# Start-up loads and engine warm-up, bias staging buffer, and the final-norm tail of the fused block

A Trainium2 kernel in Tile, reviewed for correctness before it was run.

## The reference

~~~python
import math
import jax, jax.numpy as jnp
from jax import lax
import numpy as np
D_MODEL = 2048
BATCH = 1
SEQ = 256
DEPTH = 1
N_MEM = 256
HEAD_DIM = 128
N_ATTN_HEADS = 8
ATTN_WIDTH = N_ATTN_HEADS * HEAD_DIM
CONV_CH = D_MODEL // 2
MIX_WIDTH = ATTN_WIDTH + CONV_CH
IN_WIDTH = 3 * ATTN_WIDTH + 2 * CONV_CH
CONV_K = 31
MOBA_BLOCK = 256
MOBA_TOPK = 3
Q_CHUNK = 64
N_BUCKETS = 32
MAX_DISTANCE = 2048
N_CROSS_HEADS = 4
CROSS_HEAD_DIM = 128
CROSS_WIDTH = N_CROSS_HEADS * CROSS_HEAD_DIM
D_FF = 4 * D_MODEL
EPS = 1e-6
kernel_name = "hybrid_moba_conformer_xattn_block"
def rmsnorm(x, g):
    xf = x.astype(jnp.float32)
    y = xf * lax.rsqrt(jnp.mean(xf * xf, axis=-1, keepdims=True) + EPS)
    return (y * g.astype(jnp.float32)).astype(x.dtype)
def layernorm(x, g, b):
    xf = x.astype(jnp.float32)
    mu = jnp.mean(xf, axis=-1, keepdims=True)
    xc = xf - mu
    var = jnp.mean(xc * xc, axis=-1, keepdims=True)
    y = xc * lax.rsqrt(var + EPS) * g.astype(jnp.float32) + b.astype(jnp.float32)
    return y.astype(x.dtype)
def t5_bucket(dist):
    max_exact = N_BUCKETS // 2
    nf = jnp.maximum(dist, max_exact).astype(jnp.float32)
    large = max_exact + (jnp.log(nf / max_exact) / math.log(MAX_DISTANCE / max_exact)
                         * (N_BUCKETS - max_exact)).astype(jnp.int32)
    large = jnp.minimum(large, N_BUCKETS - 1)
    return jnp.where(dist < max_exact, dist, large)
def moba_attention(q, k, v, dist_bias):
    B, H, S, Dh = q.shape
    nb = -(-S // MOBA_BLOCK)
    pad = nb * MOBA_BLOCK - S
    kp = jnp.pad(k, ((0, 0), (0, 0), (0, pad), (0, 0)))
    vp = jnp.pad(v, ((0, 0), (0, 0), (0, pad), (0, 0)))
    kb = kp.reshape(B, H, nb, MOBA_BLOCK, Dh)
    vb = vp.reshape(B, H, nb, MOBA_BLOCK, Dh)
    kbar = jnp.mean(kb.astype(jnp.float32), axis=3)
    k_eff = min(MOBA_TOPK, nb)
    scale = HEAD_DIM ** -0.5
    bi = jnp.arange(B)[:, None, None, None]
    hi = jnp.arange(H)[None, :, None, None]
    blk_offs = jnp.arange(MOBA_BLOCK)
    def chunk(ci):
        start = ci * Q_CHUNK
        qc = lax.dynamic_slice_in_dim(q, start, Q_CHUNK, axis=2)
        own = start // MOBA_BLOCK
        qpos = start + jnp.arange(Q_CHUNK)
        gate = jnp.einsum('bhqd,bhnd->bhqn', qc.astype(jnp.float32), kbar)
        gate = jnp.where(jnp.arange(nb) < own, gate, -jnp.inf)
        _, idx = lax.top_k(gate, k_eff)
        valid = jnp.arange(k_eff) < own
        ks = kb[bi, hi, idx]
        vs = vb[bi, hi, idx]
        kpos = idx[..., None] * MOBA_BLOCK + blk_offs
        d_sel = jnp.maximum(qpos[:, None, None] - kpos, 0)
        s_sel = (jnp.einsum('bhqd,bhqjkd->bhqjk', qc, ks).astype(jnp.float32) * scale
                 + dist_bias[hi[..., None], d_sel])
        s_sel = jnp.where(valid[:, None], s_sel, -jnp.inf)
        s_sel = s_sel.reshape(B, H, Q_CHUNK, k_eff * MOBA_BLOCK)
        ko = lax.dynamic_slice_in_dim(kp, own * MOBA_BLOCK, MOBA_BLOCK, axis=2)
        vo = lax.dynamic_slice_in_dim(vp, own * MOBA_BLOCK, MOBA_BLOCK, axis=2)
        d_own = qpos[:, None] - (own * MOBA_BLOCK + blk_offs)[None, :]
        s_own = (jnp.einsum('bhqd,bhkd->bhqk', qc, ko).astype(jnp.float32) * scale
                 + dist_bias[:, jnp.maximum(d_own, 0)][None])
        s_own = jnp.where(d_own >= 0, s_own, -jnp.inf)
        p = jax.nn.softmax(jnp.concatenate([s_sel, s_own], axis=-1), axis=-1)
        p_sel = p[..., :k_eff * MOBA_BLOCK].reshape(B, H, Q_CHUNK, k_eff, MOBA_BLOCK)
        p_own = p[..., k_eff * MOBA_BLOCK:]
        out = (jnp.einsum('bhqjk,bhqjkd->bhqd', p_sel.astype(vs.dtype), vs)
               + jnp.einsum('bhqk,bhkd->bhqd', p_own.astype(vo.dtype), vo))
        return out.astype(q.dtype)
    outs = lax.map(chunk, jnp.arange(S // Q_CHUNK))
    return outs.transpose(1, 0, 3, 2, 4).reshape(B, S, H * Dh)
def conformer_conv(u, conv_w, conv_b, ln_g, ln_b):
    val, gt = jnp.split(u, 2, axis=-1)
    h = val * jax.nn.sigmoid(gt)
    h = lax.conv_general_dilated(h, conv_w[:, None, :].astype(h.dtype), window_strides=(1,),
                                 padding=[(CONV_K - 1, 0)],
                                 dimension_numbers=('NWC', 'WIO', 'NWC'),
                                 feature_group_count=CONV_CH) + conv_b
    h = layernorm(h, ln_g, ln_b)
    return jax.nn.silu(h)
def cross_attention(n, m, wq, wk, wv, wo):
    B, S, _ = n.shape
    M = m.shape[1]
    q = (n @ wq).reshape(B, S, N_CROSS_HEADS, CROSS_HEAD_DIM)
    k = (m @ wk).reshape(B, M, N_CROSS_HEADS, CROSS_HEAD_DIM)
    v = (m @ wv).reshape(B, M, N_CROSS_HEADS, CROSS_HEAD_DIM)
    s = jnp.einsum('bshd,bmhd->bhsm', q, k).astype(jnp.float32) * CROSS_HEAD_DIM ** -0.5
    p = jax.nn.softmax(s, axis=-1).astype(v.dtype)
    o = jnp.einsum('bhsm,bmhd->bshd', p, v).reshape(B, S, CROSS_WIDTH)
    return o @ wo
def setup_inputs(seed: int = 0) -> dict:
    key = jax.random.key(seed)
    ks = jax.random.split(key, 24)
    f32 = jnp.float32
    nrm = lambda k, shape, s: jax.random.normal(k, shape, f32) * s
    gain = lambda k, shape: 1.0 + 0.02 * jax.random.normal(k, shape, f32)
    L = DEPTH
    return {
        "x": jax.random.normal(ks[0], (BATCH, SEQ, D_MODEL), f32),
        "mem": jax.random.normal(ks[1], (BATCH, N_MEM, D_MODEL), f32),
        "g_mix": gain(ks[2], (L, D_MODEL)),
        "w_in": nrm(ks[3], (L, D_MODEL, IN_WIDTH), D_MODEL ** -0.5),
        "conv_w": nrm(ks[4], (L, CONV_K, CONV_CH), CONV_K ** -0.5),
        "conv_b": nrm(ks[5], (L, CONV_CH), 0.02),
        "conv_ln_g": gain(ks[6], (L, CONV_CH)),
        "conv_ln_b": nrm(ks[7], (L, CONV_CH), 0.02),
        "w_out": nrm(ks[8], (L, MIX_WIDTH, D_MODEL), MIX_WIDTH ** -0.5),
        "rel_bias": nrm(ks[9], (N_BUCKETS, N_ATTN_HEADS), 0.5),
        "g_cross": gain(ks[10], (L, D_MODEL)),
        "g_mem": gain(ks[11], (L, D_MODEL)),
        "wq_c": nrm(ks[12], (L, D_MODEL, CROSS_WIDTH), D_MODEL ** -0.5),
        "wk_c": nrm(ks[13], (L, D_MODEL, CROSS_WIDTH), D_MODEL ** -0.5),
        "wv_c": nrm(ks[14], (L, D_MODEL, CROSS_WIDTH), D_MODEL ** -0.5),
        "wo_c": nrm(ks[15], (L, CROSS_WIDTH, D_MODEL), CROSS_WIDTH ** -0.5),
        "g_mlp": gain(ks[16], (L, D_MODEL)),
        "w1": nrm(ks[17], (L, D_MODEL, D_FF), D_MODEL ** -0.5),
        "w2": nrm(ks[18], (L, D_FF, D_MODEL), D_FF ** -0.5),
        "g_final": gain(ks[19], (D_MODEL,)),
    }
def reference(x, mem, g_mix, w_in, conv_w, conv_b, conv_ln_g, conv_ln_b, w_out, rel_bias,
              g_cross, g_mem, wq_c, wk_c, wv_c, wo_c, g_mlp, w1, w2, g_final):
    B, S, _ = x.shape
    dist_bias = rel_bias[t5_bucket(jnp.arange(S))].T.astype(jnp.float32)
    def to_heads(t):
        return t.reshape(B, S, N_ATTN_HEADS, HEAD_DIM).transpose(0, 2, 1, 3)
    h = x
    for l in range(DEPTH):
        n = rmsnorm(h, g_mix[l])
        z = n @ w_in[l]
        q, k, v, u = jnp.split(z, [ATTN_WIDTH, 2 * ATTN_WIDTH, 3 * ATTN_WIDTH], axis=-1)
        a = moba_attention(to_heads(q), to_heads(k), to_heads(v), dist_bias)
        c = conformer_conv(u, conv_w[l], conv_b[l], conv_ln_g[l], conv_ln_b[l])
        h = h + jnp.concatenate([a, c], axis=-1) @ w_out[l]
        h = h + cross_attention(rmsnorm(h, g_cross[l]), rmsnorm(mem, g_mem[l]),
                                wq_c[l], wk_c[l], wv_c[l], wo_c[l])
        nm = rmsnorm(h, g_mlp[l])
        h = h + jnp.square(jax.nn.relu(nm @ w1[l])) @ w2[l]
    return rmsnorm(h, g_final)
_drawn_inputs = setup_inputs
def setup_inputs(seed=0):
    import zlib
    import numpy as np
    out = dict(_drawn_inputs(seed))
    spreads = {}
    factors = {'g_mix': 5.311,
     'conv_b': 3.026,
     'conv_ln_g': 5.439,
     'conv_ln_b': 6.724,
     'g_cross': 8.0,
     'g_mem': 8.0,
     'g_mlp': 10.147,
     'g_final': 8.443}
    for name, (base, spread) in spreads.items():
        noise = np.random.default_rng([zlib.crc32(name.encode()), seed]).standard_normal(out[name].shape)
        drawn = base * np.exp(spread * noise) if base else spread * noise
        out[name] = __import__('jax').numpy.asarray(drawn.astype(out[name].dtype))
    for name, factor in factors.items():
        out[name] = (out[name] * factor).astype(out[name].dtype)
    return out
~~~

## The kernel before

This version passed the check below.

~~~python
import math
from contextlib import ExitStack
import concourse.bass as bass
import concourse.tile as tile
from concourse import mybir
from concourse.masks import make_identity
from concourse._compat import with_exitstack
F32 = mybir.dt.float32
F32R = mybir.dt.float32r
AF = mybir.ActivationFunctionType
OP = mybir.AluOpType
AX = mybir.AxisListType
P = 128
T = 256
D = 2048
KT = D // P
CONV_CH = 1024
CONV_K = 31
N_HEADS = 8
N_CROSS = 4
N_BUCKETS = 32
MAX_DISTANCE = 2048
EPS = 1e-6
SCALE = 128 ** -0.5
MASK = -1.0e30
U0, V0, QK0, MK0, MV0, WOUT0, WQ0, WO0, MLP0, NSTEP = 0, 16, 24, 40, 44, 48, 64, 68, 72, 200
G_MIX, G_CROSS, G_MEM, G_MLP, CB, LG, LB, CW = 0, 16, 32, 48, 64, 72, 80, 88
NPAR = CW + 8 * CONV_K
RAW_BUFS = 4
SPLIT_BUFS = 3
AHEAD = 2
WOUT_ORDER = [(0, 0), (1, 0), (2, 0), (0, 1), (1, 1), (2, 1), (3, 0), (3, 1)]
STEP_US = 5.25
ROOM = 128
ACT_SHIFT = {"H0": 16, "H1": 16, "H2": 112, "H3": 112, "L0": 16, "L1": 16, "L2": 112, "L3": 112}
S_SHIFT = {"Ha0": 32, "Ha1": 32, "Hc0": 96, "Hc1": 96, "La0": 32, "La1": 32, "Lc0": 96, "Lc1": 96}
MIX_STEP = 16
def bucket(d):
    half = N_BUCKETS // 2
    if d < half:
        return d
    b = half + int(math.log(d / half) / math.log(MAX_DISTANCE / half) * (N_BUCKETS - half))
    return min(b, N_BUCKETS - 1)
class Metered:
    def __init__(self, eng):
        self.eng, self.at = eng, 0.0
    def __getattr__(self, name):
        op = getattr(self.eng, name)
        def issue(out, *args, **kw):
            self.at += 0.12 + 1.05e-3 * out.free_size()
            return op(out, *args, **kw)
        return issue
class Bank:
    def __init__(self, ap):
        self.ap = ap
        self.begun = False
@with_exitstack
def tile_hybrid_block(ctx: ExitStack, tc: tile.TileContext, xT, memT, w, par, rel, gfin, out):
    nc = tc.nc
    act, dve, pool, pe = nc.scalar, Metered(nc.vector), nc.gpsimd, nc.tensor
    ctx.enter_context(tc.manual_schedule())
    sb = ctx.enter_context(tc.tile_pool(name="sb", bufs=1))
    ps = ctx.enter_context(tc.tile_pool(name="ps", bufs=1, space=bass.MemoryType.PSUM))
    dr = ctx.enter_context(tc.tile_pool(name="dr", bufs=1, space=bass.MemoryType.DRAM))
    count = [0]
    def nm(s):
        count[0] += 1
        return f"{s}_{count[0]}"
    def ring(shape=(P, 512)):
        return sb.tile(list(shape), F32, tag="ring", name=nm("ring"), bufs=7)
    def small():
        return sb.tile([P, 16], F32, tag="small", name=nm("small"), bufs=4)
    def bank(tag):
        return Bank(ps.tile([P, 512], F32, tag=tag, name=nm(tag), bufs={"mm": 4, "cv": 2, "sm": 2}[tag]))
    def mm(bk, o, lhsT, rhs, stop):
        pe.matmul(o, lhsT=lhsT, rhs=rhs, start=not bk.begun, stop=stop, skip_group_check=True)
        bk.begun = True
    def mm3(bk, o, a, b, stop):
        mm(bk, o, a[0], b[0], False)
        mm(bk, o, a[0], b[1], False)
        mm(bk, o, a[1], b[0], stop)
    ident = sb.tile([P, P], F32, name="ident")
    ones = sb.tile([P, P], F32, name="ones")
    part = sb.tile([P, NPAR], F32, name="part")
    rr = sb.tile([P, 16], F32, name="rr")
    def col(base, i):
        return part[:, base + i:base + i + 1]
    hT = [sb.tile([P, 4, T], F32, tag=f"hT{g}", name=f"hT{g}") for g in range(4)]
    raw, wh, wl = {}, {}, {}
    def load(j):
        if j < NSTEP:
            raw[j] = sb.tile([P, 2048], F32, tag="raw", name=f"raw{j}", bufs=RAW_BUFS)
            if j:
                nc.sync.dma_start(raw[j], w[j])
    nc.sync.dma_start(part[:, 0:CB], par[:, 0:CB])
    load(0)
    for i in range(4):
        nc.sync.dma_start(hT[0][:, i, :], xT[:, i, :])
        nc.sync.dma_start(raw[0][:, i * 512:(i + 1) * 512], w[0, :, i * 512:(i + 1) * 512])
    for g in range(1, 4):
        nc.sync.dma_start(hT[g], xT[:, 4 * g:4 * g + 4, :])
        load(g)
    nc.sync.dma_start(part[:, CB:], par[:, CB:])
    relt = sb.tile([8, N_BUCKETS], F32, name="relt")
    nc.sync.dma_start(relt, rel)
    make_identity(nc, ident)
    pool.memset(ones, 1.0)
    hooks = {}
    def at(place, j, fn, frac=0):
        hooks.setdefault((place, j), []).append((frac, fn))
    def run_hooks(place, j):
        for _, fn in hooks.pop((place, j), []):
            fn()
    def split_tiles(j):
        wh[j] = sb.tile([P, 2048], F32R, tag="wh", name=f"wh{j}", bufs=SPLIT_BUFS)
        wl[j] = sb.tile([P, 2048], F32R, tag="wl", name=f"wl{j}", bufs=SPLIT_BUFS)
    def split_high(j):
        if j < NSTEP:
            split_tiles(j)
            act.activation(wh[j], raw[j], AF.Copy)
    def on_pool(j):
        return 8 <= j < WOUT0 and j % 7 == 4
    def split_low(j):
        if j < NSTEP:
            if on_pool(j):
                for i in range(4):
                    s = slice(i * 512, (i + 1) * 512)
                    pool.tensor_sub(wl[j][:, s], raw[j][:, s], wh[j].bitcast(F32)[:, s])
            else:
                dve.tensor_sub(wl[j], raw[j], wh[j].bitcast(F32))
    act_tiles = {}
    def shifted(tag, shift, name=None):
        t = sb.tile([P, 4 * T + ROOM], F32R, tag=tag, name=nm(name or tag))
        return t[:, shift:shift + 4 * T].rearrange("p (a b) -> p a b", a=4)
    def new_act(g):
        act_tiles[g] = tuple(shifted(f"act{x}{g}", ACT_SHIFT[f"{x}{g}"]) for x in "HL")
    def split_act(g, src, gain, i):
        hi, lo = act_tiles[g]
        c = col(gain, 4 * g + i)
        act.activation(hi[:, i, :], src[:, i, :], AF.Copy, scale=c)
        dve.scalar_tensor_tensor(lo[:, i, :], src[:, i, :], c, hi.bitcast(F32)[:, i, :],
                                 op0=OP.mult, op1=OP.subtract)
    def split_act_group(g, src, gain):
        new_act(g)
        for i in range(4):
            split_act(g, src, gain, i)
    def act_pair(kt):
        hi, lo = act_tiles[kt // 4]
        return hi[:, kt % 4, :], lo[:, kt % 4, :]
    class Stats:
        def __init__(self, n, eps):
            self.n, self.eps, self.acc = n, eps, None
        def add(self, src, eng):
            if self.acc is None:
                self.acc = sb.tile([P, 2, T], F32, tag="acc512", name=nm("acc512"))
                act.activation(self.acc, src, AF.Square)
            else:
                sq = ring((P, 2, T))
                act.activation(sq, src, AF.Square)
                eng.tensor_tensor(self.acc, self.acc, sq, op=OP.add)
        def group(self, src, eng):
            self.add(src[:, 0:2, :], eng)
            self.add(src[:, 2:4, :], eng)
        def fold(self):
            dve.tensor_tensor(self.acc[:, 0, :], self.acc[:, 0, :], self.acc[:, 1, :], op=OP.add)
        def totals(self):
            bk = bank("sm")
            for t in range(2):
                mm(bk, bk.ap[:, t:t + 1], self.acc[:, 0, t * P:(t + 1) * P], ones[:, 0:1], True)
            self.tot = bk.ap
        def chain(self, r):
            rsqrt(self.tot[:, 0:2], r, 2, self.n, self.eps)
    def rsqrt(tot, r, k, n, eps):
        s = small()
        v, y, a = s[:, 0:k], s[:, k:2 * k], s[:, 2 * k:3 * k]
        dve.tensor_scalar(v, tot, 1.0 / n, eps, op0=OP.mult, op1=OP.add)
        act.activation(y, v, AF.Sqrt)
        dve.reciprocal(y, y)
        dve.tensor_tensor(a, v, y, op=OP.mult)
        dve.tensor_tensor(a, a, y, op=OP.mult)
        dve.tensor_scalar(a, a, -0.5, 1.5, op0=OP.mult, op1=OP.add)
        dve.tensor_tensor(r, y, a, op=OP.mult)
    def spread(r):
        bk = bank("sm")
        for t in range(2):
            pe.transpose(bk.ap[:, t * P:(t + 1) * P], r[:, t:t + 1].to_broadcast([P, P]), ident)
        rb = sb.tile([P, T], F32, tag="Rb", name=nm("Rb"), bufs=2)
        act.copy(rb, bk.ap[:, :T])
        return rb
    def twice(rb):
        return rb.unsqueeze(1).to_broadcast([P, 2, T])
    def pair(ap):
        return ap.rearrange("p (a b) -> p a b", a=2)
    r_x, r_m, r_ln, r_1, r_2, rs_1 = (rr[:, 2 * i:2 * i + 2] for i in range(6))
    dram_rev = dr.tile([8, P * 383], F32, name="dram_rev")
    bias = sb.tile([P, 8, T], F32, tag="acc0", name="bias")
    def make_bias():
        rev = ring((8, 512))
        pool.memset(rev[:, 0:384], MASK)
        d = 0
        while d < T:
            e = d
            while e + 1 < T and bucket(e + 1) == bucket(d):
                e += 1
            b = bucket(d)
            pool.tensor_copy(rev[:, 255 - e:256 - d], relt[:, b:b + 1].to_broadcast([8, e - d + 1]))
            d = e + 1
        return rev
    def spread_bias():
        act.dma_start(dram_rev.rearrange("h (p j) -> h p j", p=P),
                      rev[:, 0:383].unsqueeze(1).to_broadcast([8, P, 383]))
    def load_bias():
        nc.sync.dma_start(bias, bass.AP(tensor=dram_rev.tensor, offset=dram_rev.offset + 127,
                                        ap=[[382, P], [P * 383, 8], [1, T]]))
    pe_units = {}
    def weight_stationary(j, banks, kg, acts, kts=4, cols=512, last=None):
        units = []
        nf = cols // P
        for i in range(kts):
            def unit(i=i):
                for m in range(nf):
                    s = slice(i * cols + m * P, i * cols + (m + 1) * P)
                    bk = banks[m // 2]
                    mm3(bk, bk.ap[:, (m % 2) * T:(m % 2 + 1) * T], (wh[j][:, s], wl[j][:, s]),
                        acts(kg * 4 + i), last and i == kts - 1)
            units.append(unit)
        return units
    def act_stationary(j, banks, kg, acts, last, ts=(0, 1), kts=4):
        units = []
        for i in range(kts):
            def unit(i=i):
                hi, lo = acts(kg * 4 + i)
                for t in ts:
                    s = slice(t * P, (t + 1) * P)
                    c = slice(i * 512, (i + 1) * 512)
                    mm3(banks[t], banks[t].ap, (hi[:, s], lo[:, s]), (wh[j][:, c], wl[j][:, c]),
                        last and i == kts - 1)
            units.append(unit)
        return units
    def block(j0, n, kind, acts, evac, place="pre", lag=0, tag="mm"):
        banks = []
        def open_banks():
            banks.extend([bank(tag), bank(tag)])
        for k in range(n):
            def make(k=k):
                if k == 0:
                    open_banks()
                return kind(j0 + k, banks, k, acts, last=(k == n - 1))
            pe_units[j0 + k] = make
        at(place, j0 + n + lag, lambda: evac(banks))
    st_x = Stats(D, EPS)
    RB = {}
    def split_both(j, g):
        new_act(g)
        split_tiles(j)
        for i in range(4):
            s = slice(i * 512, (i + 1) * 512)
            split_act(g, hT[g], G_MIX, i)
            act.activation(wh[j][:, s], raw[j][:, s], AF.Copy)
            dve.tensor_sub(wl[j][:, s], raw[j][:, s], wh[j].bitcast(F32)[:, s])
    split_both(0, 0)
    split_both(1, 1)
    for g in range(4):
        at("late", 2 + g // 2, lambda g=g: st_x.group(hT[g], dve))
    at("late", 4, st_x.fold)
    at("mid", 5, st_x.totals, 3)
    at("mid", 5, lambda: st_x.chain(r_x), 3)
    def spread_x():
        RB["x"] = spread(r_x)
        RB["qk"] = sb.tile([P, 2, T], F32, name="RbS")
        act.activation(RB["qk"][:, 0, :], RB["x"], AF.Copy, scale=SCALE)
        act.copy(RB["qk"][:, 1, :], RB["x"])
    at("mid", 6, spread_x, 1)
    background = []
    hp = {}
    csum = [None]
    def conv_ops(i):
        cv = [None]
        def begin():
            cv[0] = [bank("cv").ap[:, 0:T], bank("cv").ap[:, 0:T]]
        def tap(c, j):
            if c == 0 and j == 0:
                begin()
            src = hp[i][:, c, j:j + T]
            wc = col(CW, (2 * i + c) * CONV_K + j)
            if j == 0:
                dve.tensor_scalar(cv[0][c], src, wc, None, op0=OP.mult)
            else:
                dve.scalar_tensor_tensor(cv[0][c], src, wc, cv[0][c], op0=OP.mult, op1=OP.add)
        def evac():
            for c in range(2):
                act.activation(hp[i][:, c, CONV_K - 1:], cv[0][c], AF.Identity, bias=col(CB, 2 * i + c))
            done = hp[i][:, :, CONV_K - 1:]
            if i == 1:
                csum[0] = sb.tile([P, 2, T], F32, tag="acc512", name="csum")
                pool.tensor_add(csum[0], hp[0][:, :, CONV_K - 1:], done)
            elif i > 1:
                pool.tensor_add(csum[0], csum[0], done)
            return True
        for j in range(CONV_K):
            for c in range(2):
                background.append(lambda c=c, j=j: tap(c, j))
        background.append(evac)
    def evac_u(i, banks):
        hp[i] = sb.tile([P, 2, T + CONV_K - 1], F32, tag="hp", name=f"hp{i}", bufs=4)
        pool.memset(hp[i][:, :, 0:CONV_K - 1], 0.0)
        for c in range(2):
            t = ring((P, 2, T))
            dve.tensor_tensor(t, pair(banks[c].ap), twice(RB["x"]), op=OP.mult)
            act.activation(t[:, 1, :], t[:, 1, :], AF.Sigmoid)
            pool.tensor_mul(hp[i][:, c, CONV_K - 1:], t[:, 0, :], t[:, 1, :])
        conv_ops(i)
    for i in range(4):
        block(U0 + 4 * i, 4, weight_stationary, act_pair, lambda b, i=i: evac_u(i, b), lag=3 if i == 0 else 0)
    memraw = []
    st_m = Stats(D, EPS)
    MIX = ["a0", "a1", "c0", "c1"]
    def load_mem():
        for g in range(4):
            t = sb.tile([P, 4, T], F32, tag=f"mix{'HL'[g // 2]}{MIX[2 + g % 2]}", name=f"mem{g}")
            nc.sync.dma_start(t, memT[:, 4 * g:4 * g + 4, :])
            memraw.append(t)
    rev = make_bias()
    at("early", 8, spread_bias)
    at("early", 20, load_bias)
    at("early", 5, load_mem)
    for g in range(4):
        at("pre", 8 + g, lambda g=g: st_m.group(memraw[g], pool))
    at("late", 13, st_m.fold)
    at("mid", 14, st_m.totals, 2)
    at("mid", 14, lambda: st_m.chain(r_m), 2)
    def spread_m():
        RB["m"] = spread(r_m)
    at("mid", 16, spread_m, 2)
    for g in range(4):
        at("pre", (38, 39, 40, 42)[g], lambda g=g: split_act_group(g, memraw[g], G_MEM))
    vv = [None]
    def evac_v(b, banks):
        if b == 0:
            vv[0] = sb.tile([P, 2, 1024], F32, tag="acc1", name="vv")
        for t in range(2):
            act.activation(vv[0][:, t, b * 512:(b + 1) * 512], banks[t].ap, AF.Copy, scale=r_x[:, t:t + 1])
    for b in range(2):
        block(V0 + 4 * b, 4, act_stationary, act_pair, lambda bk, b=b: evac_v(b, bk))
    mix = {}
    def mix_tiles(key):
        if key not in mix:
            mix[key] = tuple(shifted(f"mix{x}{key}", (S_SHIFT[x + key] + MIX_STEP) % ROOM) for x in "HL")
        return mix[key]
    def evac_split(dst, i, src):
        hi, lo = dst
        act.activation(hi[:, i, :], src, AF.Copy)
        dve.tensor_sub(lo[:, i, :], src, hi.bitcast(F32)[:, i, :])
    def self_attention(b):
        st = {}
        s0 = QK0 + 4 * b + 4
        heads = (2 * b, 2 * b + 1)
        def evac_qk(banks):
            for h, bk in zip(heads, banks):
                st["qk", h] = ring((P, 2, T))
                dve.tensor_tensor(st["qk", h], pair(bk.ap), RB["qk"], op=OP.mult)
        def scores():
            for h in heads:
                bk = bank("sm")
                q, k = st["qk", h][:, 0, :], st["qk", h][:, 1, :]
                mm(bk, bk.ap[:, 0:P], q[:, 0:P], k[:, 0:P], True)
                mm(bk, bk.ap[:, P:3 * P], q[:, P:T], k, True)
                st["s", h] = bk.ap
        def softmax_a():
            for h in heads:
                pr, s = ring(), small()
                st["p", h], st["z", h] = pr, s
                for t, (lo, hi), bs in ((0, (0, P), bias[:, h, P:T]), (1, (P, 3 * P), bias[:, h, :])):
                    dve.tensor_tensor_reduce(pr[:, lo:hi], in0=st["s", h][:, lo:hi], in1=bs, scale=1.0,
                                             scalar=MASK, op0=OP.add, op1=OP.max, accum_out=s[:, t:t + 1])
                dve.tensor_scalar(s[:, 2:4], s[:, 0:2], -1.0, None, op0=OP.mult)
        def softmax_b():
            for h in heads:
                pr, s = st["p", h], st["z", h]
                for t, (lo, hi) in ((0, (0, P)), (1, (P, 3 * P))):
                    act.activation(pr[:, lo:hi], pr[:, lo:hi], AF.Exp, bias=s[:, 2 + t:3 + t],
                                   accum_out=s[:, 4 + t:5 + t])
        def softmax_c():
            for h in heads:
                pr, s = st["p", h], st["z", h]
                dve.reciprocal(s[:, 6:8], s[:, 4:6])
                for t, (lo, hi) in ((0, (0, P)), (1, (P, 3 * P))):
                    act.activation(pr[:, lo:hi], pr[:, lo:hi], AF.Copy, scale=s[:, 6 + t:7 + t])
        def transposes():
            for h in heads:
                bk = bank("sm")
                for i in range(3):
                    pe.transpose(bk.ap[:, i * P:(i + 1) * P], st["p", h][:, i * P:(i + 1) * P], ident)
                st["t", h] = ring()
                act.copy(st["t", h][:, 0:3 * P], bk.ap[:, 0:3 * P])
        def values():
            for h in heads:
                bk = bank("sm")
                c = slice(h * P, (h + 1) * P)
                mm(bk, bk.ap[:, 0:T], vv[0][:, 0, c], st["t", h][:, 0:T], False)
                mm(bk, bk.ap[:, P:T], vv[0][:, 1, c], st["t", h][:, T:3 * P], True)
                st["o", h] = bk.ap[:, 0:T]
        def evac_o():
            for h in heads:
                evac_split(mix_tiles(MIX[h // 4]), h % 4, st["o", h])
        block(QK0 + 4 * b, 4, weight_stationary, act_pair, evac_qk, place="early")
        at("post", s0, scores)
        at("pre", s0 + 1, softmax_a)
        at("late", s0 + 1, softmax_b)
        at("late", s0 + 1, softmax_c)
        at("mid", s0 + 2, transposes, 2)
        at("mid", s0 + 3, values, 2)
        at("pre", s0 + 4, evac_o)
    for b in range(4):
        self_attention(b)
    kv = [None, None, None]
    def evac_mk(banks):
        kvt = sb.tile([P, 2048], F32, tag="acc1", name="kvt")
        kv[0] = kvt[:, 0:1024].rearrange("p (a b) -> p a b", a=4)
        kv[1] = kvt[:, 1024:2048].rearrange("p (a b) -> p a b", a=2)
        for n in range(2):
            dve.tensor_tensor(kv[0][:, 2 * n:2 * n + 2, :], pair(banks[n].ap), twice(RB["m"]), op=OP.mult)
    def evac_mv(banks):
        for t in range(2):
            act.activation(kv[1][:, t, :], banks[t].ap, AF.Copy, scale=r_m[:, t:t + 1])
    block(MK0, 4, weight_stationary, act_pair, evac_mk)
    block(MV0, 4, act_stationary, act_pair, evac_mv)
    ln = {}
    st_c = Stats(CONV_CH, EPS)
    def body(i):
        return hp[i][:, :, CONV_K - 1:]
    def ln_mean():
        while background:
            background.pop(0)()
        bk = bank("sm")
        for i in range(2):
            mm(bk, bk.ap[:, 0:T], ones, csum[0][:, i, :], i == 1)
        ln["mean"] = bk.ap[:, 0:T]
    def ln_center():
        m = sb.tile([P, T], F32, tag="Rb", name="mean", bufs=2)
        act.activation(m, ln["mean"], AF.Copy, scale=-1.0 / CONV_CH)
        for i in range(4):
            dve.tensor_tensor(body(i), body(i), twice(m), op=OP.add)
        ln["sq"] = [sb.tile([P, 2, T], F32, tag="acc512", name="lnacc")] + [ring((P, 2, T)) for _ in range(3)]
        for i in range(4):
            act.activation(ln["sq"][i], body(i), AF.Square)
    def ln_sum():
        st_c.acc = ln["sq"][0]
        for i in range(1, 4):
            dve.tensor_tensor(st_c.acc, st_c.acc, ln["sq"][i], op=OP.add)
        st_c.fold()
    def ln_scale(i):
        y = body(i)
        dve.tensor_tensor(y, y, twice(RB["ln"]), op=OP.mult)
        sg, z = ring((P, 2, T)), ring((P, 2, T))
        for c in range(2):
            ct = 2 * i + c
            act.activation(sg[:, c, :], y[:, c, :], AF.Sigmoid, scale=col(LG, ct), bias=col(LB, ct))
            act.activation(z[:, c, :], y[:, c, :], AF.Identity, scale=col(LG, ct), bias=col(LB, ct))
        ln[i] = sg, z
    def ln_silu(i):
        sg, z = ln[i]
        dve.tensor_tensor(z, z, sg, op=OP.mult)
        hi, lo = mix_tiles(MIX[2 + i // 2])
        s = slice(2 * (i % 2), 2 * (i % 2) + 2)
        act.activation(hi[:, s, :], z, AF.Copy)
        dve.tensor_sub(lo[:, s, :], z, hi.bitcast(F32)[:, s, :])
    LN0 = 46
    at("mid", LN0, ln_mean, 2)
    at("post", LN0, ln_center)
    at("late", LN0 + 1, ln_sum)
    at("mid", LN0 + 2, st_c.totals, 3)
    at("mid", LN0 + 2, lambda: st_c.chain(r_ln), 3)
    def spread_ln():
        RB["ln"] = spread(r_ln)
    at("mid", LN0 + 3, spread_ln, 2)
    for i in range(4):
        at("pre", LN0 + 4 + i, lambda i=i: ln_scale(i))
        at("late", LN0 + 4 + i, lambda i=i: ln_silu(i))
    st_1 = Stats(D, EPS)
    def mix_pair(half):
        def acts(kt):
            t = mix[MIX[2 * half + kt // 4]]
            return t[0][:, kt % 4, :], t[1][:, kt % 4, :]
        return acts
    def add_residual(g, banks):
        for n in range(2):
            d = hT[g][:, 2 * n:2 * n + 2, :]
            dve.tensor_tensor(d, pair(banks[n].ap), d, op=OP.add)
    wout_banks = {}
    j = WOUT0
    for b, half in WOUT_ORDER:
        for kg in range(2):
            def make(j=j, b=b, half=half, kg=kg):
                if half == 0 and kg == 0:
                    wout_banks[b] = [bank("cv" if b == 2 else "mm"), bank("cv" if b == 2 else "mm")]
                return weight_stationary(j, wout_banks[b], kg, mix_pair(half), last=half == 1 and kg == 1)
            pe_units[j] = make
            j += 1
        if half == 1:
            def evac(b=b):
                add_residual(b, wout_banks[b])
                split_act_group(b, hT[b], G_CROSS)
                st_1.group(hT[b], dve if b == 3 else pool)
                if b == 3:
                    st_1.fold()
            at("early" if b == 3 else "pre", j, evac)
    at("post", WQ0, st_1.totals)
    def chain_1():
        st_1.chain(r_1)
        dve.tensor_scalar(rs_1, r_1, SCALE, None, op0=OP.mult)
    at("early", WQ0 + 1, chain_1)
    cx = {}
    cx_o = []
    def wq_units(h):
        def make():
            bk = cx["bank", h] = bank("cv")
            o = bk.ap[:, 0:T]
            j = WQ0 + h
            def unit(g):
                def go():
                    for i in range(4):
                        kt = 4 * g + i
                        s = slice(kt * P, (kt + 1) * P)
                        mm3(bk, o, (wh[j][:, s], wl[j][:, s]), act_pair(kt), kt == KT - 1)
                return go
            return [unit(g) for g in range(4)]
        return make
    def cx_q(h):
        cx["q", h] = ring()
        dve.tensor_copy(cx["q", h][:, 0:T], cx["bank", h].ap[:, 0:T])
    def cx_s(h):
        bk = bank("sm")
        for t in range(2):
            mm(bk, bk.ap[:, t * T:(t + 1) * T], cx["q", h][:, t * P:(t + 1) * P], kv[0][:, h, :], True)
        s, pr = small(), ring((P, 2, T))
        cx["p", h], cx["z", h] = pr, s
        sc = pair(bk.ap)
        dve.tensor_reduce(s[:, 0:2], sc, axis=AX.X, op=OP.max)
        dve.scalar_tensor_tensor(s[:, 2:4], s[:, 0:2], -1.0, rs_1, op0=OP.mult, op1=OP.mult)
        for t in range(2):
            act.activation(pr[:, t, :], sc[:, t, :], AF.Exp, bias=s[:, 2 + t:3 + t], scale=rs_1[:, t:t + 1],
                           accum_out=s[:, 4 + t:5 + t])
        dve.reciprocal(s[:, 6:8], s[:, 4:6])
        for t in range(2):
            dve.tensor_scalar(pr[:, t, :], pr[:, t, :], s[:, 6 + t:7 + t], None, op0=OP.mult)
    def cx_t(h):
        bk = bank("sm")
        for m in range(2):
            for t in range(2):
                pe.transpose(bk.ap[:, m * T + t * P:m * T + (t + 1) * P], cx["p", h][:, t, m * P:(m + 1) * P], ident)
        cx["t", h] = ring((P, 2, T))
        act.copy(cx["t", h], pair(bk.ap))
    def cx_v(h):
        bk = bank("sm")
        for m in range(2):
            mm(bk, bk.ap[:, 0:T], kv[1][:, m, h * P:(h + 1) * P], cx["t", h][:, m, :], m == 1)
        cx["o", h] = bk.ap[:, 0:T]
    def cx_e(h):
        if not cx_o:
            mix.clear()
            cx_o.append(mix_tiles("a0"))
        evac_split(cx_o[0], h, cx["o", h])
    for h in range(N_CROSS):
        pe_units[WQ0 + h] = wq_units(h)
        at("early", WQ0 + h + 1, lambda h=h: cx_q(h))
        if h < 3:
            at("mid", WQ0 + h + 1, lambda h=h: cx_s(h), 3 if h == 0 else 2)
        if h < 2:
            at("mid", WQ0 + h + 2, lambda h=h: cx_t(h), 2)
            at("post", WQ0 + h + 2, lambda h=h: cx_v(h))
            at("early", WQ0 + h + 3, lambda h=h: cx_e(h))
    wo_banks = {}
    st_2 = Stats(D, EPS)
    def wo_split0():
        mix_hi = [sb.tile([P, 1024], F32R, tag=f"mixH{k}", name=nm("wo0h")) for k in ("a1", "c0")]
        mix_lo = [sb.tile([P, 1024], F32R, tag=f"mixL{k}", name=nm("wo0l")) for k in ("a1", "c0")]
        cx["wo0"] = (mix_hi, mix_lo)
        for i in range(2):
            s = slice(i * 1024, (i + 1) * 1024)
            act.activation(mix_hi[i], raw[WO0][:, s], AF.Copy)
        for i in range(2):
            s = slice(i * 1024, (i + 1) * 1024)
            dve.tensor_sub(mix_lo[i], raw[WO0][:, s], mix_hi[i].bitcast(F32))
    def wo_unit(b, k):
        def go():
            if b not in wo_banks:
                wo_banks[b] = [bank("cv" if b == 2 else "mm"), bank("cv" if b == 2 else "mm")]
            banks = wo_banks[b]
            rhs = (cx_o[0][0][:, k, :], cx_o[0][1][:, k, :])
            for m in range(4):
                if b == 0:
                    s = slice((k % 2) * 512 + m * P, (k % 2) * 512 + (m + 1) * P)
                    lhs = (cx["wo0"][0][k // 2][:, s], cx["wo0"][1][k // 2][:, s])
                else:
                    s = slice(k * 512 + m * P, k * 512 + (m + 1) * P)
                    lhs = (wh[WO0 + b][:, s], wl[WO0 + b][:, s])
                bk = banks[m // 2]
                mm3(bk, bk.ap[:, (m % 2) * T:(m % 2 + 1) * T], lhs, rhs, k == 3)
        return go
    U = wo_unit
    wo_plan = {
        68: [lambda: cx_t(2), U(0, 0), lambda: cx_s(3), U(0, 1), lambda: cx_v(2), U(1, 0), lambda: cx_e(2)],
        69: [U(1, 1), lambda: cx_t(3), U(0, 2), lambda: cx_v(3), U(1, 2), lambda: cx_e(3)],
        70: [U(0, 3), U(1, 3), U(2, 0), U(2, 1)],
        71: [U(2, 2), U(2, 3), U(3, 0), U(3, 1), U(3, 2), U(3, 3)],
    }
    for jj, plan in wo_plan.items():
        pe_units[jj] = lambda plan=plan: plan
    def wo_split(b):
        split_act_group(b, hT[b], G_MLP)
    def wo_add(b):
        add_residual(b, wo_banks[b])
    def wo_turn():
        wo_add(0)
        split(71)
        wo_add(1)
        wo_split(0)
        split(72)
    at("post", 70, wo_turn)
    at("early", 72, lambda: wo_split(1))
    at("early", 73, lambda: wo_add(2))
    at("early", 73, lambda: wo_split(2))
    at("early", 74, lambda: wo_add(3))
    at("early", 74, lambda: wo_split(3))
    at("late", 72, lambda: st_2.group(hT[0], pool))
    at("late", 73, lambda: st_2.group(hT[1], pool))
    at("late", 73, lambda: st_2.group(hT[2], pool))
    at("late", 74, lambda: st_2.group(hT[3], dve))
    at("late", 75, st_2.fold)
    at("mid", 76, st_2.totals, 2)
    at("mid", 76, lambda: st_2.chain(r_2), 2)
    def spread_2():
        RB["2"] = spread(r_2)
    at("mid", 77, spread_2, 1)
    sT = {}
    acc = []
    ssq = sb.tile([P, 32], F32, name="ssq")
    gb = []
    def evac_w1(b, banks):
        sT[b] = tuple(shifted(f"mix{x}{MIX[b]}", S_SHIFT[x + MIX[b]], f"s{x}{b}") for x in "HL")
        for n in range(2):
            y, s = ring((P, 2, T)), ring((P, 2, T))
            d = slice(2 * n, 2 * n + 2)
            dve.scalar_tensor_tensor(y, pair(banks[n].ap), 0.0, twice(RB["2"]), op0=OP.max, op1=OP.mult)
            act.activation(s, y, AF.Square)
            act.activation(sT[b][0][:, d, :], y, AF.Square)
            dve.tensor_sub(sT[b][1][:, d, :], s, sT[b][0].bitcast(F32)[:, d, :])
    def s_pair(kt):
        hi, lo = sT[kt // 4]
        return hi[:, kt % 4, :], lo[:, kt % 4, :]
    def transpose_h(t, g):
        if not acc:
            acc.extend(sb.tile([P, D], F32, tag=f"acc{i}", name=f"acc{i}") for i in range(2))
        bk = bank("sm")
        for i in range(4):
            pe.transpose(bk.ap[:, i * P:(i + 1) * P], hT[g][:, i, t * P:(t + 1) * P], ident)
        act.copy(acc[t][:, g * 512:(g + 1) * 512], bk.ap)
    for t in range(2):
        for g in range(4):
            at("mid", MLP0 + 6 + t * 4 + g, lambda t=t, g=g: transpose_h(t, g), 2)
    def load_gfin():
        for c in range(4):
            gt = sb.tile([P, 512], F32, tag=f"hT{c}", name=f"gb{c}")
            nc.sync.dma_start(gt, gfin[c * 512:(c + 1) * 512].partition_broadcast(P))
            gb.append(gt)
    at("early", MLP0 + 20, load_gfin)
    def acc_add(t, cb, bk):
        d = acc[t][:, cb * 512:(cb + 1) * 512]
        dve.tensor_tensor(d, bk.ap, d, op=OP.add)
    def acc_square(t, cb):
        d = acc[t][:, cb * 512:(cb + 1) * 512]
        act.activation(ring(), d, AF.Square, accum_out=ssq[:, 8 * t + cb:8 * t + cb + 1])
    def finish(t, bk):
        st = small()
        part_, v, y, a = (st[:, i:i + 1] for i in range(4))
        r = rr[:, 12 + t:13 + t]
        rows = slice(t * P, (t + 1) * P)
        dve.tensor_reduce(v, ssq[:, 8 * t:8 * t + 3], axis=AX.X, op=OP.add)
        dve.tensor_scalar(part_, v, 1.0 / D, EPS, op0=OP.mult, op1=OP.add)
        for i in range(2):
            c = slice(1536 + i * T, 1536 + (i + 1) * T)
            d = acc[t][:, c]
            dve.tensor_tensor(d, bk.ap[:, i * T:(i + 1) * T], d, op=OP.add)
            act.activation(ring()[:, 0:T], d, AF.Square, accum_out=ssq[:, 8 * t + 3 + i:8 * t + 4 + i])
            pool.tensor_mul(d, d, gb[3][:, i * T:(i + 1) * T])
            dve.scalar_tensor_tensor(part_ if i == 0 else v, ssq[:, 8 * t + 3 + i:8 * t + 4 + i], 1.0 / D, part_,
                                     op0=OP.mult, op1=OP.add)
        act.activation(y, v, AF.Sqrt)
        dve.reciprocal(y, y)
        dve.scalar_tensor_tensor(a, v, y, y, op0=OP.mult, op1=OP.mult)
        dve.tensor_scalar(a, a, -0.5, 1.5, op0=OP.mult, op1=OP.add)
        dve.tensor_tensor(r, y, a, op=OP.mult)
        for c in (0, 1, 2, 3):
            d = acc[t][:, c * 512:(c + 1) * 512]
            if c in (1, 3):
                act.activation(d, d, AF.Copy, scale=r)
            else:
                dve.tensor_scalar(d, d, r, None, op0=OP.mult)
            nc.sync.dma_start(out[rows, c * 512:(c + 1) * 512], d)
    for q in range(4):
        j0 = MLP0 + 32 * q
        for b in range(4):
            block(j0 + 4 * b, 4, weight_stationary, act_pair, lambda bk, b=b: evac_w1(b, bk),
                  lag=2 if q == b == 0 else 0)
        for cb in range(4):
            jc = j0 + 16 + 4 * cb
            if q == 3 and cb == 3:
                banks = []
                def first(kg, jc=jc):
                    def make():
                        if kg == 0:
                            banks.extend([bank("mm"), bank("mm")])
                        return act_stationary(jc + kg, banks, kg, s_pair, False)
                    return make
                pe_units[jc] = first(0)
                pe_units[jc + 1] = first(1)
                pe_units[jc + 2] = lambda jc=jc: (
                    act_stationary(jc + 2, banks, 2, s_pair, False, ts=(0,))
                    + act_stationary(jc + 3, banks, 3, s_pair, True, ts=(0,)))
                pe_units[jc + 3] = lambda jc=jc: (
                    act_stationary(jc + 2, banks, 2, s_pair, False, ts=(1,))
                    + act_stationary(jc + 3, banks, 3, s_pair, True, ts=(1,)))
                at("pre", jc + 3, lambda: finish(0, banks[0]))
                at("post", jc + 3, lambda: finish(1, banks[1]))
                continue
            def evac_w2(banks, q=q, cb=cb):
                for t in range(2):
                    acc_add(t, cb, banks[t])
                    if q == 3:
                        acc_square(t, cb)
                        d = acc[t][:, cb * 512:(cb + 1) * 512]
                        pool.tensor_mul(d, d, gb[cb])
            block(jc, 4, act_stationary, s_pair, evac_w2)
    def fill(until):
        while background and dve.at + 0.4 < until:
            if background.pop(0)():
                break
    def split(j):
        if j == WO0:
            wo_split0()
        elif j < 4:
            split_both(j, j)
        else:
            split_high(j)
            split_low(j)
    DELAYED = {70: 68, 71: 70, 72: 70, 73: 71}
    for j in range(NSTEP):
        start = STEP_US * j
        dve.at = max(dve.at, start)
        run_hooks("early", j)
        if j + AHEAD + 2 < NSTEP and j + AHEAD + 2 not in raw:
            load(j + AHEAD + 2)
        k = j + AHEAD
        if k < 4 or k == WO0:
            split(k)
            run_hooks("pre", j)
        else:
            if k not in DELAYED:
                split_high(k)
            run_hooks("pre", j)
            if on_pool(k):
                fill(start + STEP_US + 0.2)
            else:
                fill(start + 2.4)
                dve.at = max(dve.at, start + 1.9)
            if k not in DELAYED:
                split_low(k)
        run_hooks("late", j)
        fill(start + STEP_US + 0.2)
        units = pe_units[j]()
        mids = sorted(hooks.pop(("mid", j), []), key=lambda x: x[0])
        for i, u in enumerate(units):
            while mids and mids[0][0] <= i:
                mids.pop(0)[1]()
            u()
        for _, fn in mids:
            fn()
        run_hooks("post", j)
        for k, place in DELAYED.items():
            if place == j and k not in wh:
                split(k)
    assert not hooks, list(hooks)
def weight_chunks(np, w_in, wk, wv, w_out, wq, wo, w1, w2):
    chunks = []
    def put(cols, rows):
        a = cols[rows]
        chunks.append(a.reshape(-1, P, a.shape[1]).transpose(1, 0, 2).reshape(P, 2048))
    def rows(g):
        return slice(g * 512, (g + 1) * 512)
    for i in range(4):
        c = np.concatenate([w_in[:, base + ct * P:base + (ct + 1) * P]
                            for ct in (2 * i, 2 * i + 1) for base in (3072, 4096)], axis=1)
        for g in range(4):
            put(c, rows(g))
    for b in range(2):
        for g in range(4):
            put(w_in[:, 2048 + b * 512:2048 + (b + 1) * 512], rows(g))
    for b in range(4):
        c = np.concatenate([w_in[:, base + h * P:base + (h + 1) * P]
                            for h in (2 * b, 2 * b + 1) for base in (0, 1024)], axis=1)
        for g in range(4):
            put(c, rows(g))
    for c in (wk, wv):
        for g in range(4):
            put(c, rows(g))
    for b, half in WOUT_ORDER:
        for g in range(2):
            put(w_out[:, b * 512:(b + 1) * 512], rows(2 * half + g))
    for h in range(N_CROSS):
        put(wq[:, h * P:(h + 1) * P], slice(None))
    for b in range(4):
        put(wo[:, b * 512:(b + 1) * 512], slice(None))
    for q in range(4):
        for b in range(4):
            for g in range(4):
                put(w1[:, q * 2048 + b * 512:q * 2048 + (b + 1) * 512], rows(g))
        for cb in range(4):
            for g in range(4):
                put(w2[:, cb * 512:(cb + 1) * 512], rows(4 * q + g))
    return np.stack(chunks)
def kernel(**inputs):
    import numpy as np
    import concourse.bacc as bacc
    from concourse.bass_utils import run_bass_kernel_spmd
    a = {k: np.asarray(v) for k, v in inputs.items()}
    def features(v):
        return np.ascontiguousarray(v.reshape(T, KT, P).transpose(2, 1, 0))
    def cols(v):
        return v.reshape(-1, P).T
    conv_w = a["conv_w"][0].reshape(CONV_K, 8, P).transpose(2, 1, 0).reshape(P, 8 * CONV_K)
    host = {
        "xT": features(a["x"][0]),
        "memT": features(a["mem"][0]),
        "w": weight_chunks(np, a["w_in"][0], a["wk_c"][0], a["wv_c"][0], a["w_out"][0], a["wq_c"][0],
                           a["wo_c"][0], a["w1"][0], a["w2"][0]),
        "par": np.ascontiguousarray(np.concatenate(
            [cols(a["g_mix"][0]), cols(a["g_cross"][0]), cols(a["g_mem"][0]), cols(a["g_mlp"][0]),
             cols(a["conv_b"][0]), cols(a["conv_ln_g"][0]), cols(a["conv_ln_b"][0]), conv_w], axis=1)),
        "rel": np.ascontiguousarray(a["rel_bias"].T),
        "gfin": np.ascontiguousarray(a["g_final"]),
    }
    nc = bacc.Bacc("TRN2", target_bir_lowering=False, num_devices=1, dynamic_dma_scratch_size=1024)
    arrays, args = {}, []
    for name, v in host.items():
        arrays[f"in_{name}_dram"] = v
        args.append(nc.dram_tensor(f"in_{name}_dram", v.shape, mybir.dt.from_np(v.dtype), kind="ExternalInput").ap())
    args.append(nc.dram_tensor("out_0_dram", (T, D), F32, kind="ExternalOutput").ap())
    with tile.TileContext(nc) as tc:
        tile_hybrid_block(tc, *args)
    r = run_bass_kernel_spmd(nc, [arrays], core_ids=[0])
    return r.results[0]["out_0_dram"].reshape(1, T, D)
~~~

## The change

The change shortens both ends of the kernel. At the start it issues the first activation loads from the scalar queue beside the weight loads, touches the activation table early, and runs throw-away transposes, meant to warm the PE before real matmuls arrive. The bias staging row moves out of the `ring` buffers into a conv buffer that is idle at that time. At the end, the factor -0.5 of the Newton step is folded into the final gain ahead of time, the last matmuls are ordered by column half, and scaling and output stores are spread over two engines and two DMA queues.

~~~diff
--- before.py
+++ after.py
@@ -30,8 +30,9 @@
 SPLIT_BUFS = 3
 AHEAD = 2
 WOUT_ORDER = [(0, 0), (1, 0), (2, 0), (0, 1), (1, 1), (2, 1), (3, 0), (3, 1)]
 STEP_US = 5.25
+WARM = 14
 ROOM = 128
 ACT_SHIFT = {"H0": 16, "H1": 16, "H2": 112, "H3": 112, "L0": 16, "L1": 16, "L2": 112, "L3": 112}
 S_SHIFT = {"Ha0": 32, "Ha1": 32, "Hc0": 96, "Hc1": 96, "La0": 32, "La1": 32, "Lc0": 96, "Lc1": 96}
 MIX_STEP = 16
@@ -94,18 +95,22 @@
                 nc.sync.dma_start(raw[j], w[j])
     nc.sync.dma_start(part[:, 0:CB], par[:, 0:CB])
     load(0)
     for i in range(4):
-        nc.sync.dma_start(hT[0][:, i, :], xT[:, i, :])
+        act.dma_start(hT[0][:, i, :], xT[:, i, :])
         nc.sync.dma_start(raw[0][:, i * 512:(i + 1) * 512], w[0, :, i * 512:(i + 1) * 512])
     for g in range(1, 4):
         nc.sync.dma_start(hT[g], xT[:, 4 * g:4 * g + 4, :])
         load(g)
     nc.sync.dma_start(part[:, CB:], par[:, CB:])
     relt = sb.tile([8, N_BUCKETS], F32, name="relt")
     nc.sync.dma_start(relt, rel)
+    pool.memset(ones, 1.0)
     make_identity(nc, ident)
-    pool.memset(ones, 1.0)
+    act.activation(rr[:, 14:15], ones[:, 0:1], AF.Copy)
+    warm = bank("sm")
+    for i in range(WARM):
+        pe.transpose(warm.ap[:, (i % 4) * P:(i % 4 + 1) * P], ones, ident)
     hooks = {}
     def at(place, j, fn, frac=0):
         hooks.setdefault((place, j), []).append((frac, fn))
     def run_hooks(place, j):
@@ -194,9 +199,10 @@
     r_x, r_m, r_ln, r_1, r_2, rs_1 = (rr[:, 2 * i:2 * i + 2] for i in range(6))
     dram_rev = dr.tile([8, P * 383], F32, name="dram_rev")
     bias = sb.tile([P, 8, T], F32, tag="acc0", name="bias")
     def make_bias():
-        rev = ring((8, 512))
+        rev = sb.tile([P, 2, T + CONV_K - 1], F32, tag="hp", name="rev", bufs=4)
+        rev = rev.rearrange("p a b -> p (a b)")[0:8, 0:512]
         pool.memset(rev[:, 0:384], MASK)
         d = 0
         while d < T:
             e = d
@@ -670,35 +676,54 @@
         dve.tensor_tensor(d, bk.ap, d, op=OP.add)
     def acc_square(t, cb):
         d = acc[t][:, cb * 512:(cb + 1) * 512]
         act.activation(ring(), d, AF.Square, accum_out=ssq[:, 8 * t + cb:8 * t + cb + 1])
+    def prepare_gain():
+        for g in gb:
+            pool.tensor_scalar(g, g, -0.5, None, op0=OP.mult)
+    at("late", MLP0 + 24, prepare_gain)
     def finish(t, bk):
         st = small()
         part_, v, y, a = (st[:, i:i + 1] for i in range(4))
         r = rr[:, 12 + t:13 + t]
         rows = slice(t * P, (t + 1) * P)
         dve.tensor_reduce(v, ssq[:, 8 * t:8 * t + 3], axis=AX.X, op=OP.add)
         dve.tensor_scalar(part_, v, 1.0 / D, EPS, op0=OP.mult, op1=OP.add)
-        for i in range(2):
-            c = slice(1536 + i * T, 1536 + (i + 1) * T)
-            d = acc[t][:, c]
+        ends = [acc[t][:, 1536 + i * T:1536 + (i + 1) * T] for i in range(2)]
+        for i, d in enumerate(ends):
             dve.tensor_tensor(d, bk.ap[:, i * T:(i + 1) * T], d, op=OP.add)
+        for i, d in enumerate(ends):
             act.activation(ring()[:, 0:T], d, AF.Square, accum_out=ssq[:, 8 * t + 3 + i:8 * t + 4 + i])
             pool.tensor_mul(d, d, gb[3][:, i * T:(i + 1) * T])
+        for i in range(2):
             dve.scalar_tensor_tensor(part_ if i == 0 else v, ssq[:, 8 * t + 3 + i:8 * t + 4 + i], 1.0 / D, part_,
                                      op0=OP.mult, op1=OP.add)
         act.activation(y, v, AF.Sqrt)
         dve.reciprocal(y, y)
         dve.scalar_tensor_tensor(a, v, y, y, op0=OP.mult, op1=OP.mult)
-        dve.tensor_scalar(a, a, -0.5, 1.5, op0=OP.mult, op1=OP.add)
-        dve.tensor_tensor(r, y, a, op=OP.mult)
-        for c in (0, 1, 2, 3):
-            d = acc[t][:, c * 512:(c + 1) * 512]
-            if c in (1, 3):
+        dve.scalar_tensor_tensor(r, a, -3.0, y, op0=OP.add, op1=OP.mult)
+        for lo, hi, on_act in ((0, 256, False), (1280, 1664, True), (256, 768, False), (1664, 2048, True),
+                               (768, 1280, False)):
+            d = acc[t][:, lo:hi]
+            if on_act:
                 act.activation(d, d, AF.Copy, scale=r)
+                act.dma_start(out[rows, lo:hi], d)
             else:
                 dve.tensor_scalar(d, d, r, None, op0=OP.mult)
-            nc.sync.dma_start(out[rows, c * 512:(c + 1) * 512], d)
+                nc.sync.dma_start(out[rows, lo:hi], d)
+    def last_units(jc, banks):
+        units = []
+        for half in range(2):
+            o = banks[1].ap[:, half * T:(half + 1) * T]
+            for kg in (2, 3):
+                def unit(half=half, kg=kg, o=o):
+                    for i in range(4):
+                        hi, lo = s_pair(kg * 4 + i)
+                        c = slice(i * 512 + half * T, i * 512 + (half + 1) * T)
+                        mm3(banks[1], o, (hi[:, P:], lo[:, P:]), (wh[jc + kg][:, c], wl[jc + kg][:, c]),
+                            kg == 3 and i == 3)
+                units.append(unit)
+        return units
     for q in range(4):
         j0 = MLP0 + 32 * q
         for b in range(4):
             block(j0 + 4 * b, 4, weight_stationary, act_pair, lambda bk, b=b: evac_w1(b, bk),
@@ -717,11 +742,9 @@
                 pe_units[jc + 1] = first(1)
                 pe_units[jc + 2] = lambda jc=jc: (
                     act_stationary(jc + 2, banks, 2, s_pair, False, ts=(0,))
                     + act_stationary(jc + 3, banks, 3, s_pair, True, ts=(0,)))
-                pe_units[jc + 3] = lambda jc=jc: (
-                    act_stationary(jc + 2, banks, 2, s_pair, False, ts=(1,))
-                    + act_stationary(jc + 3, banks, 3, s_pair, True, ts=(1,)))
+                pe_units[jc + 3] = lambda jc=jc: last_units(jc, banks)
                 at("pre", jc + 3, lambda: finish(0, banks[0]))
                 at("post", jc + 3, lambda: finish(1, banks[1]))
                 continue
             def evac_w2(banks, q=q, cb=cb):
~~~

## The check

The check is the build for the chip, then a run in the instruction-level simulator with its race detector on. The run must end, and the outputs must be finite and agree with the reference within bounds. The ways it can end:

A. it passes
B. a data race: two accesses to the same memory (SBUF, PSUM or DRAM) that nothing orders, a PSUM bank conflict among them
C. a semaphore race: a wait that different increments can meet, or an increment or clear that is not ordered with a wait and can change what the wait sees
D. deadlock or hang: instructions wait on each other for ever, whether the build finds the cycle, the simulator stops, or the run times out
E. NaN or inf turns up in an output or on the way
F. wrong values: finite, but they differ from the reference by more than the check allows
G. a read of memory that was never written or still holds another tile's data, or an access out of bounds
H. the build refuses the kernel: no space, an operand or instruction that the hardware rules do not allow, or a check of the builder such as low-precision accumulation
I. the chip stops the program with an error

## The review, before the run

**PSUM in the tail (least trusted).** `last_units` finishes columns 0:256 of `banks[1]` and then columns 256:512. The first read of the bank in `finish(1, banks[1])` is of `bk.ap[:, 0:T]`. If only address ranges ordered these, VectorE could read one half while the PE writes the other half of the same bank and quadrants. The Trainium skill's PSUM page calls that a collision. Tile, however, orders any two accesses by different engines to one bank of a tile. The hook is `at("post", jc + 3, ...)`, after every unit is issued, so the first add waits for the last matmul. The split may gain little, but it is ordered.

**Accumulation.** Steps jc and jc+1 already wrote all 512 columns of `banks[1]`, so `begun` is True and every matmul in `last_units` has start False on set bits. Each half gets kg 2 and 3 with i 0..3, that is kt 8..15, in the old order. Weights are `wh[jc + kg]`, chunks 198 and 199, with columns `i*512 + half*256`, width 256. `hi[:, P:]` is tokens 128:256. Stopping half 0 while half 1 continues in the same bank is what `weight_stationary` already does.

**Final norm algebra.** Before: r = y(1.5 - 0.5a). Now r = (a - 3)y, and the gain is multiplied by -0.5, so the product is y(3 - a)/2, the same value. The gain reaches each column once: blocks 0 to 2 in `evac_w2` for q = 3, block 3 in `finish`. Squares are taken before the gain multiply in both places. `prepare_gain` runs at step 96. The `gb` loads are issued at step 92 and the first use is at step 188, so all four tiles exist and are scaled once.

**Output coverage.** The ranges 0:256, 256:768, 768:1280, 1280:1664 and 1664:2048 are disjoint and cover 2048. Range 1280:1664 straddles blocks 2 and 3; both Pool multiplies precede it in program order and overlap it, so both are waited on. Each store follows its scaling op on the same bytes.

**`rev` in tag `hp`.** Four slots: `rev` is first written before the loop, hp0 at step 7, hp1 at 8, hp2 at 12, hp3 at 16. hp3 must take `rev`'s slot. The last reader of `rev` is the DMA in `spread_bias` at early step 8, earlier in program order than hp3's memset, so there is no cycle. The view has 572 columns per partition cut to 512 on 8 partitions. The DMA reads 0:383 and the memset writes 0:384, so nothing unwritten is read. hp3 writes all its columns before the taps.

**Warm-up.** `ones` and `ident` are filled on Pool before ACT and PE read them. `rr[:, 14:15]` is unused: the r values take 0:12 and `finish` takes 12 and 13. The `warm` bank has PE writes only, so it frees after 14 transposes and both `sm` slots are available at step 5. Later users of that bank begin with start True or with transposes, so stale written-bits do not matter.

**DMA queues.** hT[0] now loads from ACT and some stores leave from ACT. Tile gives the waits for its DMAs. The older version already mixed an ACT DMA (`spread_bias`) among the SP loads and passed. Same-lane reuse across queues at the start and end is the remaining doubt.

**Operand rules.** `pool.tensor_scalar` on an fp32 SBUF tile is an ordinary elementwise op with an immediate. The transposes are fp32 in and out. There are no new SBUF or PSUM tags: mm 4 + cv 2 + sm 2 is still 8 banks.

**`finish` ordering.** Both adds come first, then both squares with separate `ssq` columns, then the two sums through `part_` into `v`. The values match the older loop. Two `ring` buffers are needed out of seven.

Chances: A 90%, B 3%, C 2%, D 1%, E 0.5%, F 1%, G 1%, H 1%, I 0.5%.

Forecast: A.

## The result

The version passed the check. It also gave the right result on a Trainium2 chip.

## Which parts matter

Each of these was run through the same check:

- the change without its part at lines 98 to 98 (from `nc.sync.dma_start(hT[0][:, i, :], xT[:, i, :])`) of the kernel before: passed the check
- the change without its part at lines 106 to 198 (from `make_identity(nc, ident)`) of the kernel before: passed the check
- the change without its part at lines 692 to 723 (from `dve.tensor_scalar(a, a, -0.5, 1.5, op0=OP.mult, op1=OP.add)`) of the kernel before: gave wrong values ("output 0 (1, 256, 2048): relative error 1.500e+00 (under 2e-2 is asked for); farthest at (0, 63, 1873): -21.968263626098633 for 43.93651580810547")

## Why

**Result.** The full version passed the check and gave the right result on a Trainium2 chip. Leaving a part out of the change also tells which places carry weight.

**Gain and Newton factor.** This is the one tight coupling that the runs show. `prepare_gain` scales every gain tile with `pool.tensor_scalar(g, g, -0.5, None, op0=OP.mult)`. `finish` then computes `dve.scalar_tensor_tensor(r, a, -3.0, y, op0=OP.add, op1=OP.mult)`, so r is (a - 3)y, and the product is y(3 - a)/2 times the gain, as before.

With the part at lines 692 to 723 left out, the old ending y(1.5 - 0.5a) returns while the gain stays multiplied by -0.5. Every output should then be -0.5 times the right one. The run reports "-21.968263626098633 for 43.93651580810547", a ratio of -0.5, and a relative error of 1.5, which is |-0.5 - 1|. Either half alone is wrong: by the same algebra the new r with an unscaled gain would give -2 times the right output (not run). Scaling the gain twice, or scaling it after its first use, would also be wrong (not run). The load is at step 92, the scaling at `MLP0 + 24` = 96, and the first use is at step 188.

**Last matmuls.** `last_units` writes `banks[1]` in two column halves. `finish(1, banks[1])` hangs on `at("post", jc + 3, ...)`, and Tile tracks PSUM by bank, so the first add waits for all of them. Both halves continue sums that steps 196 and 197 began over all 512 columns, so `begun` is already True. A fresh `Bank` object for the second half would set start again and lose the partial sums (not run). The left-out run above also restored the old matmul order, so it says nothing about the order alone.

**Output ranges.** 0:256, 256:768, 768:1280, 1280:1664 and 1664:2048 cover 2048 columns once. Each store follows its scaling in code on the same bytes, and Tile supplies the wait, on either queue. The range 1280:1664 crosses a gain-block boundary, but both Pool multiplies on it come earlier in code. A gap between two ranges would leave output columns unwritten (not run).

**The squares.** In `finish`, each Square is issued before `pool.tensor_mul` on the same `d`, so Tile makes the in-place multiply wait. With the two swapped, the norm would include the gain (not run).

**`rev` in tag `hp`.** `rev` and hp0 to hp3 are five tiles on four slots, and hp0 to hp2 are still read long after step 16, so the slot that is reused is that of `rev`. Its taker is hp3 at step 16 at the latest; the code does not show which slot hp1 is given at step 8. The last reader of `rev` is the `spread_bias` DMA at early step 8, which stands in code before both hp1 and hp3, so the taker waits for something earlier in code. Had `spread_bias` been placed after step 16, hp3 would wait for a release that comes later in code (not run).

**Warm-up.** `pool.memset(ones, 1.0)` and `make_identity` stand before the early activation and the transposes. Leaving the memset below the activation would make it read memory never written (not run). The `warm` bank has no reader, and column 14 of `rr` has no other user.

**Other left-out runs.** Putting hT[0] back on the sync queue passes, and so does restoring the start-up part with `rev` in `ring`. Neither part is needed for correctness, and the rest does not depend on them.

**Not settled.** The runs do not isolate the reordered matmuls, the store queues or the split of `ends`. Nothing shown measures the time gained.

## On a chip

A simulator pass alone leaves open what the silicon does where engines share a PSUM bank; the Trainium skill's PSUM page says that a collision there ends the run with an error status and can return wrong data. Here that gap is closed for the values by the stated right result on a Trainium2 chip. The effect on time of the warm-up transposes and of the second store queue rests on nothing shown.

## The review in hindsight

The review was right, and the step that decided it was the algebra: "Now r = (a - 3)y, and the gain is multiplied by -0.5, so the product is y(3 - a)/2, the same value." Together with the check that the gain is scaled once, at step 96, before its first use at 188, this covers what broke in the one of the three left-out runs that failed. The left-out run confirms it, with a reported output that is -0.5 times the reference to within rounding.

It named the shared PSUM bank in the tail as the least trusted place and closed it with the "post" hook and bank-level tracking, which held. The slot count for tag `hp` was worked out from the steps 7, 8, 12 and 16 and agrees with the code.

One doubt was left open: "Same-lane reuse across queues at the start and end is the remaining doubt." The full run passed with the race detector on. The review had already written "Tile gives the waits for its DMAs", which answers the doubt for a DMA on either queue. It gave the doubt little weight, so the forecast did not suffer.

## What to carry to other kernels

When a constant factor is moved from one operand to another, find every use of both and check that each output gets the factor exactly once; an output off by a clean ratio such as -0.5 points to a half-applied move. When a scratch tile moves to another tag, count that tag's slots in order of first write and check that the tile's last reader stands in code before the taker of its slot. When matmuls into one PSUM bank are split by columns, check that later parts do not set the start flag again while partial sums in that bank are still to be added to, and that readers wait for the whole bank.
